# A change to a kernel

A Trainium2 kernel in Tile. Each change is traced through the code before it is run; then its result is given, and at the end why.

## The inputs

From the reference program:

~~~python
D_MODEL = 1024
BATCH = 1
SEQ = 512
DEPTH = 2
N_MIXERS = 2
PLE_DIM = 256
D_FF = 4 * D_MODEL
EPS = 1e-6
HG_KDIM = 128
HG_HEADS = D_MODEL // HG_KDIM
HG_VDIM = D_MODEL // HG_HEADS
HG_QK = HG_HEADS * HG_KDIM
HG_V = HG_HEADS * HG_VDIM
HG_CHUNK = 64
N_HGRN = (DEPTH + 1) // 2
MLA_HEADS = 16
MLA_Q_RANK = 384
MLA_KV_RANK = 256
MLA_NOPE = 128
MLA_ROPE = 64
MLA_V = 128
ROPE_BASE = 10000.0
Q_BLOCK = 128
N_MLA = DEPTH // 2
DEPTH_2 = 1
N_MEM = 256
MIX_WIDTH = D_MODEL
DA_WIDTH = MIX_WIDTH // 2
CV_WIDTH = MIX_WIDTH - DA_WIDTH
DA_HEADS = 4
DA_VDIM = DA_WIDTH // DA_HEADS
DA_QKDIM = DA_VDIM // 2
ROT_DIM = DA_QKDIM // 4
ROPE_THETA = 500000.0
CV_KERNEL = 31
X_HEADS = 4
X_HEAD_DIM = D_MODEL // X_HEADS
D_FF_2 = 2816
FFN_KERNEL = 3
Q_COLS = DA_HEADS * 2 * DA_QKDIM
K_COLS = DA_HEADS * 2 * DA_QKDIM
V_COLS = DA_HEADS * DA_VDIM
CV_COLS = 2 * CV_WIDTH
IN_COLS = Q_COLS + K_COLS + V_COLS + CV_COLS
_drawn_inputs = setup_inputs
def setup_inputs(seed=0):
    out = dict(first_inputs(seed))
    for name, value in second_inputs(seed + 1).items():
        if name != "x":
            out[name + "_2"] = value
    return out
def setup_inputs(seed=0):
    import zlib
    import numpy as np
    out = dict(_drawn_inputs(seed))
    spreads = {}
    factors = {'mla_q_norm': 7.23,
     'norm_mix_g_2': 8.0,
     'lam_q1_2': 8.0,
     'lam_k1_2': 8.0,
     'lam_q2_2': 8.0,
     'lam_k2_2': 8.0,
     'subln_g_2': 8.0,
     'cv_dw_b_2': 8.0,
     'cv_ln_g_2': 8.0,
     'cv_ln_b_2': 8.0,
     'norm_cross_g_2': 8.0,
     'norm_mem_g_2': 8.0,
     'norm_ffn_g_2': 8.0,
     'norm_final_g_2': 2.857}
    for name, (base, spread) in spreads.items():
        noise = np.random.default_rng([zlib.crc32(name.encode()), seed]).standard_normal(out[name].shape)
        drawn = base * np.exp(spread * noise) if base else spread * noise
        out[name] = __import__('jax').numpy.asarray(drawn.astype(out[name].dtype))
    for name, factor in factors.items():
        out[name] = (out[name] * factor).astype(out[name].dtype)
    return out
~~~

## The kernel

This version passes the check below. Parts that the changes do not touch are left out, as marked.

~~~python
from contextlib import ExitStack
import numpy as np
import concourse.bass as bass
import concourse.tile as tile
from concourse import mybir
from concourse._compat import with_exitstack
from concourse.masks import make_identity
F32 = mybir.dt.float32
F32R = mybir.dt.float32r
I32 = mybir.dt.int32
U8 = mybir.dt.uint8
AF = mybir.ActivationFunctionType
ALU = mybir.AluOpType
AX = mybir.AxisListType
MUL, ADD, SUB, MAX = ALU.mult, ALU.add, ALU.subtract, ALU.max
P = 128
S = 512
D = 1024
KT = D // P
NT = S // P
EPS = 1e-6
HALF = [slice(0, 256), slice(256, 512)]
FULL = slice(0, 512)
RSQRT_STEPS = ((0.703952253 * 2.38924456, -0.703952253), (1.5 * (1 + 3.1e-7), -0.5 * (1 + 3.1e-7)))
def rope_constants():
    c = np.zeros((P, 12), np.float32)
    inv = 1.0 / (10000.0 ** (np.arange(0, 64, 2, dtype=np.float64) / 64))
    inv2 = 500000.0 ** (-np.arange(0, 16, 2, dtype=np.float64) / 16)
    for r in range(P):
        c[r, 0] = inv[r % 32]
        c[r, 1] = -1.0 if (r // 32) % 2 == 0 else 1.0
        c[r, 4:12] = inv2
    return c
@with_exitstack
def kernel_body(ctx: ExitStack, tc: tile.TileContext, I: dict, out: bass.AP, stop=None, dump=None):
    nc = tc.nc
    PSUM = bass.MemoryType.PSUM
    def pool(st, name, bufs=1, **kw):
        return st.enter_context(tc.tile_pool(name=name, bufs=bufs, **kw))
# ... lines 40 to 46 stand in the diff
    banks = {}
    bank_st = [None]
    def psum_plan(**plan):
        if bank_st[0] is not None:
            bank_st[0].close()
        bank_st[0] = ExitStack()
        banks.clear()
        for name, bufs in plan.items():
            banks[name] = bank_st[0].enter_context(
                tc.tile_pool(name="ps_" + name, bufs=bufs, space=PSUM, reuse_waits="tile"))
    ctx.callback(lambda: bank_st[0].close())
    psum_plan(mm=6, st=2)
    def phase():
        st = ExitStack()
        return st
    def ppool(st, name, bufs=1, **kw):
        return st.enter_context(tc.tile_pool(name=name, bufs=bufs, reuse_waits="tile", **kw))
    act, dve, pe, dma = nc.scalar, nc.vector, nc.tensor, nc.sync
    def r32(ap):
        return ap.bitcast(F32)
    def bank(name="mm"):
        return banks[name].tile([P, 512], F32, tag=name, name=name)
    def sbank():
# ... lines 70 to 77 stand in the diff
    nc.gpsimd.memset(ones, 1.0)
    ctab = const.tile([P, 12], F32, name="ctab")
    nc.gpsimd.dma_start(out=ctab, in_=I["const"])
    gains = {}
    def load_gains(items, eng=nc.sync):
        n = sum(ap.shape[0] for _, ap in items)
        raw = const.tile([P, P], F32, tag="graw", name="graw", bufs=2)
        r = 0
        for name, ap in items:
            eng.dma_start(out=raw[r:r + ap.shape[0], :], in_=ap)
            r += ap.shape[0]
        ps = sbank()
        pe.transpose(ps[:, :n], raw[:n, :], ident[:n, :n])
# ... lines 91 to 100 left out
    load_gains([("pre_mix_norm", rows(I["pre_mix_norm"]))], dma)
    def gcol(name, i):
        return gains[name][:, i:i + 1]
    def rsqrt_col(ms_ps, n, inv_d, tag="y"):
        ms = small.tile([P, n], F32, tag="ms", name="ms")
        dve.tensor_scalar(ms, ms_ps, inv_d, EPS, op0=MUL, op1=ADD)
        yi = small.tile([P, n], I32, tag="yi", name="yi")
        dve.tensor_scalar(yi, ms.bitcast(I32), -0.5, 0x5F1FFFF9, op0=MUL, op1=ADD)
        y = yi.bitcast(F32)
        for it, (c0, c1) in enumerate(RSQRT_STEPS):
            a = small.tile([P, n], F32, tag="nr_a", name="nr_a")
            dve.scalar_tensor_tensor(a, ms, c1, y, op0=MUL, op1=MUL)
            b = small.tile([P, n], F32, tag="nr_b", name="nr_b")
            dve.tensor_tensor(b, a, y, op=MUL)
            y2 = small.tile([P, n], F32, tag=tag if it else "nr_y", name="nr_y")
            dve.scalar_tensor_tensor(y2, b, c0, y, op0=ADD, op1=MUL)
            y = y2
        return y
    def col_sums(ps, c0, src, t0, nt):
        for i in range(nt):
            pe.matmul(ps[:, c0 + i:c0 + i + 1], lhsT=src[:, (t0 + i) * P:(t0 + i + 1) * P], rhs=ones[:, 0:1],
                      start=True, stop=True)
    def bcast(ps, c0, y, nt, y0=0):
        for i in range(nt):
            pe.matmul(ps[:, c0 + i * P:c0 + (i + 1) * P], lhsT=y[:, y0 + i:y0 + i + 1].to_broadcast([P, P]),
                      rhs=ident, start=True, stop=True)
    def sqacc(acc, src, first, sl, src_sl=None):
        s = src[:, sl if src_sl is None else src_sl]
        if first:
            act.activation(acc[:, sl], s, AF.Square)
        else:
            sq = T()
            act.activation(sq[:, sl], s, AF.Square)
            dve.tensor_tensor(acc[:, sl], acc[:, sl], sq[:, sl], op=ADD)
    def rstd_of(acc, sl, inv_d, tag="y"):
        t0, nt = sl.start // P, (sl.stop - sl.start) // P
        ps = sbank()
        col_sums(ps, 0, acc, t0, nt)
        return rsqrt_col(ps[:, :nt], nt, inv_d, tag)
    def wload(src, eng=None):
        raw = wraw.tile([P, 2048], F32, tag="raw", name="raw")
        shp = src.shape
        n = 1
        for s in shp[1:]:
            n *= s
        v = raw[:, :n]
        if len(shp) == 3:
            v = v.rearrange("p (a b) -> p a b", a=shp[1])
        elif len(shp) == 4:
            v = v.rearrange("p (a b c) -> p a b c", a=shp[1], b=shp[2])
        (eng or dma).dma_start(out=v, in_=src)
        return v
    def wsplit(src):
        a, b = src.shape[1], src.shape[2]
        hi = wsp.tile([P, 1024], F32R, tag="hi", name="hi")
        lo = wsp.tile([P, 1024], F32R, tag="lo", name="lo")
        hv = hi[:, :a * b].rearrange("p (a b) -> p a b", a=a)
        lv = lo[:, :a * b].rearrange("p (a b) -> p a b", a=a)
        act.copy(hv, src)
        dve.tensor_tensor(lv, src, r32(hv), op=SUB)
# ... lines 161 to 163 left out
    def col_units(w, c0, ncols, cw=128):
        v = wview(w)
        kt = v.shape[1]
        per = 2048 // kt
        res = []
        for c in range(c0, c0 + ncols, per):
            n = min(per, c0 + ncols - c)
            raw = wload(v[:, :, c:c + n])
            for u in range(0, n, 1024 // kt):
                un = min(1024 // kt, n - u)
                res.append(wsplit(raw[:, :, u:u + un]))
        return res
    def mm3(ps, a, b, start, stop):
        m = pe.matmul(ps, lhsT=a[0], rhs=b[0], start=start, stop=False)
        pe.matmul(ps, lhsT=a[0], rhs=b[1], start=False, stop=False)
        pe.matmul(ps, lhsT=a[1], rhs=b[0], start=False, stop=stop)
        return m
    def ws(u, k, c=slice(0, 128)):
        return u[0][:, k, c], u[1][:, k, c]
    def xs(x, k, sl=FULL):
        return x[0][k][:, sl], x[1][k][:, sl]
    def split_act(dst, src, sl=FULL, scale=None):
        hi, lo = dst
        if scale is None:
            act.copy(hi[:, sl], src)
            dve.tensor_tensor(lo[:, sl], src, r32(hi[:, sl]), op=SUB)
        else:
            act.activation(hi[:, sl], src, AF.Copy, scale=scale)
            dve.scalar_tensor_tensor(lo[:, sl], src, scale, r32(hi[:, sl]), op0=MUL, op1=SUB)
    def new_x(n=KT):
        return [xtile() for _ in range(n)], [xtile() for _ in range(n)]
    h = []
    h_st = [None]
    def open_h():
        h_st[0] = phase()
        hp = ppool(h_st[0], "hp", 8, side="right")
        h[:] = [hp.tile([P, S], F32, tag="h", name="h") for _ in range(KT)]
    ctx.callback(lambda: h_st[0].close())
    open_h()
    def vtile(tag):
        return vec.tile([P, S], F32, tag=tag, name=tag, bufs=1 if tag == "bc" else 2)
    def done(tag, src, tiles=KT):
        if stop == tag:
            for i in range(tiles):
                dma.dma_start(out=out[i], in_=src[i])
            return True
        return False
    def bc_sbuf(acc, inv_d, dst, sl=FULL, scale=None):
        y = rstd_of(acc, sl, inv_d)
        nt = (sl.stop - sl.start) // P
        ps = sbank()
        bcast(ps, 0, y, nt)
        act.copy(dst[:, sl], ps[:, :nt * P])
        return y
    def post_chain(m, acc, sl, gpost, i0, x, gpre, j0, acc2):
        y = rstd_of(acc, sl, 1.0 / D)
        nt = (sl.stop - sl.start) // P
        ps = sbank()
        bcast(ps, 0, y, nt)
        w = nt * P
        for f in range(KT):
            t = T()
            dve.tensor_tensor(t[:, sl], m[f][:, sl], ps[:, :w], op=MUL)
            dve.scalar_tensor_tensor(h[f][:, sl], t[:, sl], gcol(gpost, i0 + f), h[f][:, sl], op0=MUL, op1=ADD)
            split_act((x[0][f], x[1][f]), h[f][:, sl], sl, None if gpre is None else gcol(gpre, j0 + f))
            if acc2 is not None:
                sqacc(acc2, h[f], f == 0, sl)
    hgw = I["hg_w_in"][0]
    hgv5 = hgw.rearrange("(k p) (b n) -> p b k n", p=P, b=5)
    def hg_units(hd):
        c = slice(hd * P, (hd + 1) * P)
        us = []
        for blk in ((0, 1), (2, 4)):
            raw = wraw.tile([P, 2048], F32, tag="raw", name="raw")
# ... lines 238 to 243 left out
    with ExitStack() as st:
        xin = ppool(st, "xin", 4)
        xt = [xin.tile([P, D], F32, tag="xin", name="xin") for _ in range(NT)]
# ... lines 247 to 262 left out
        for t in range(NT):
            sq = xin.tile([P, D], F32, tag="sqx", name="sqx", bufs=1)
            act.activation(sq, xt[t], AF.Square, accum_out=ms0[:, t:t + 1])
        rs = rsqrt_col(ms0, NT, 1.0 / D)
    st = phase()
# ... lines 268 to 312 left out
    psum_plan(go=1, gu=2, ga=2, st=1, mm=2)
    def hg_v(pr):
        raw = wload(wview(hgw)[:, :, 3072 + pr * 256:3072 + (pr + 1) * 256])
# ... lines 316 to 328 left out
    def hg_proj(hd):
        us = hg_u.pop(hd) if hd in hg_u else hg_units(hd)
        res = []
# ... lines 332 to 356 left out
    def gla(hd):
# ... lines 358 to 431 left out
        sq = T()
# ... lines 433 to 436 left out
        ps = sbank()
        bcast(ps, 0, y, NT)
        yt = xtile(F32)
        dve.tensor_tensor(yt, og, ps, op=MUL)
# ... lines 441 to 460 left out
    xy = new_x()
# ... lines 462 to 464 left out
    psum_plan(mm=6, st=2)
    def sq_tile(sl):
        return T()
    def proj_post(w, x, gpost, i0, gpre, j0, mt, evac, pre):
        acc = vtile("acc")
        units = col_units(w, 0, 512)
        pss = [bank() for _ in range(4)]
# ... lines 472 to 477 left out
        units = col_units(w, 512, 512)
        acc2 = vtile("acc") if gpre is not None else None
        xn = None
        for sl in HALF:
# ... lines 482 to 487 left out
            if xn is None:
                xn = new_x()
# ... lines 490 to 493 left out
    def by_halves(units, x, n):
        pss = [bank() for _ in range(n)]
# ... lines 496 to 503 left out
    def mlp(i, x, acc_in, first_units, pre, mid=None):
        w1, w2 = I["w_mlp_in"][i], I["w_mlp_out"][i]
        w2v = wview(w2)
        with ExitStack() as st:
# ... lines 508 to 512 left out
            def make_u(c, n, ps):
# ... lines 514 to 517 left out
                hi, lo = xtile(), xtile()
# ... lines 519 to 522 left out
            def w1_step(c):
                units = first_units if c == 0 else col_units(w1, c * 512, 512)
                if c == 0:
                    pss = by_halves(units, x, 4)
# ... lines 527 to 535 left out
            def w2_units(c):
                res = []
# ... lines 538 to 541 left out
            def w2_step(c):
                units = w2_units(c)
# ... lines 544 to 560 left out
            units = w2_units(7)
            u = us.pop(7)
            acc = vtile("acc")
            xn = None
            for sl in HALF:
# ... lines 566 to 572 left out
                if xn is None:
                    xn = new_x()
# ... lines 575 to 581 left out
            acc = vtile("acc")
            acc2 = vtile("acc")
# ... lines 584 to 588 left out
            pss = by_halves(units_g, xn, 4)
            for n in range(4):
                gate(n, pss[n], FULL, n == 0)
            units = col_units(wg, 512, 512)
# ... lines 593 to 605 left out
    def ple_e(i, ep):
        wp = wview(I["w_ple_proj"][i])
        pin = wraw.tile([P, 2048], F32, tag="raw", name="raw")
# ... lines 609 to 619 left out
        raw = wload(wp)
        units = [wsplit(raw[:, :, q * 512:(q + 1) * 512]) for q in range(2)]
# ... lines 622 to 633 left out
        x, acc, nxt = proj_post(I["hg_w_out"][0], xy, "post_mix_norm", 0, "pre_mlp_norm", 0, mt, evac_copy,
                                lambda: col_units(I["w_mlp_in"][0], 0, 512))
    if done("mix0", h):
        return
    def mla_in_units():
        wi = wview(I["mla_w_in"][0])
        raw = wload(wi[:, :, 384:640])
        units = [wsplit(raw[:, :, 0:128]), wsplit(raw[:, :, 128:256])]
        raw = wload(wi[:, :, 640:704])
        kr_hi = wsp.tile([P, 1024], F32R, tag="hi", name="hi").rearrange("p (a b) -> p a b", a=8)
        kr_lo = wsp.tile([P, 1024], F32R, tag="lo", name="lo").rearrange("p (a b) -> p a b", a=8)
# ... lines 645 to 684 left out
    x, acc, units = mlp(0, x, acc, nxt, mla_in_units, mla_tables)
# ... lines 686 to 697 left out
    st = phase()
# ... lines 699 to 715 left out
        acc = vtile("acc")
# ... lines 717 to 719 left out
        ps = sbank()
# ... lines 721 to 724 left out
    for sl in HALF:
        lat = []
        for a in range(0, 6, 2):
            pss = [bank(), bank()]
# ... lines 729 to 747 left out
    def wsplit4(src):
        a, b, c = src.shape[1:]
        n = a * b * c
        hi = wsp.tile([P, 1024], F32R, tag="hi", name="hi")
        lo = wsp.tile([P, 1024], F32R, tag="lo", name="lo")
        hv = hi[:, :n].rearrange("p (a b c) -> p a b c", a=a, b=b)
        lv = lo[:, :n].rearrange("p (a b c) -> p a b c", a=a, b=b)
        act.copy(hv, src)
        dve.tensor_tensor(lv, src, r32(hv), op=SUB)
        return hv, lv
    def evac_split(ps, alloc=None):
        a, b = xtile(), xtile()
        split_act((a, b), ps)
        return a, b
    def mla_prep(g):
        raw = wraw.tile([P, 2048], F32, tag="raw", name="raw")
        rv = raw[:, :1152].rearrange("p (k h c) -> p k h c", k=3, h=2)
        dma.dma_start(out=raw[:, :1152].rearrange("p (k n) -> p k n", k=3),
                      in_=wview(I["mla_w_uq"][0])[:, :, g * 384:(g + 1) * 384])
        un = wsplit4(rv[:, :, :, 0:128])
        ur = wsplit4(rv[:, :, :, 128:192])
        raw2 = wload(wukv[:, :, g * 512:(g + 1) * 512])
        uk = wsplit(raw2)
        qst, vs = [], []
        def rope_part():
            ps = sbank()
            for k in range(3):
                mm3(ps, (ur[0][:, k].rearrange("p h c -> p (h c)"), ur[1][:, k].rearrange("p h c -> p (h c)")),
                    xs(cq, k), k == 0, k == 2)
            qr = rope(ps)
            for j in range(2):
                own, oth = slice(64 * j, 64 * j + 64), slice(64 - 64 * j, 128 - 64 * j)
                q = xtile()
                act.copy(q[own, :], qr[own, :])
                dve.tensor_tensor(q[oth, :], qr[own, :], r32(q[own, :]), op=SUB)
                qst.append(q)
        def v_part():
            for b in range(2):
                ps = sbank()
                for tt in range(2):
                    t = 2 * b + tt
                    for k in range(2):
                        hv = uk[0][:, k].rearrange("p (h c) -> p h c", h=2)[:, :, 128:256]
                        lv = uk[1][:, k].rearrange("p (h c) -> p h c", h=2)[:, :, 128:256]
                        mm3(ps[:, tt * 256:(tt + 1) * 256].rearrange("p (h c) -> p h c", h=2),
                            xs(ckv, k, slice(t * P, (t + 1) * P)), (hv, lv), k == 0, k == 1)
                vs.append(evac_split(ps))
        def head_part(j):
            ps = sbank()
            for k in range(2):
                mm3(ps, ws(uk, k, slice(j * 256, j * 256 + 128)), xs(ckv, k), k == 0, k == 1)
            kn = evac_split(ps)
            ps = sbank()
            for k in range(3):
                mm3(ps, (un[0][:, k, j], un[1][:, k, j]), xs(cq, k), k == 0, k == 2)
# ... lines 803 to 805 left out
    psum_plan(st=2, sc=3, pt=2, o=1)
    def mla_attn(hd):
        qn, qs, kn, vs = heads.pop(hd)
        j = hd % 2
        o_ps = bank("o")
        for hf in range(2):
            hi = tp.tile([P, 4, 256], F32R, tag="pt", name="pt")
            lo = tp.tile([P, 4, 256], F32R, tag="pt", name="pt")
            for qq in range(2):
                qb = 2 * hf + qq
                c = slice(qb * P, (qb + 1) * P)
                ps = bank("sc")
                mm3(ps, (qn[0][:, c], qn[1][:, c]), kn, True, False)
                pe.matmul(ps, lhsT=qs[:, c], rhs=krh, start=False, stop=False)
                pe.matmul(ps, lhsT=qs[:, c], rhs=krl, start=False, stop=True)
                mx = small.tile([P, 1], F32, tag="mx", name="mx")
                dve.tensor_reduce(mx, ps, axis=AX.X, op=MAX)
                nb = small.tile([P, 1], F32, tag="nb", name="nb")
                dve.tensor_scalar(nb, mx, -SCALE, None, op0=MUL)
                p_ = pq.tile([P, S], F32, tag="p", name="p")
                sm = small.tile([P, 1], F32, tag="sm", name="sm")
                act.activation(p_, ps, AF.Exp, bias=nb, scale=SCALE, accum_out=sm)
                rc = small.tile([P, 1], F32, tag="rc", name="rc")
                dve.reciprocal(rc, sm)
                dve.tensor_scalar(p_, p_, rc, None, op0=MUL)
                pt = bank("pt")
                for kt in range(4):
                    pe.transpose(pt[:, kt * P:(kt + 1) * P], p_[:, kt * P:(kt + 1) * P], ident)
                ptv = pt.rearrange("p (k q) -> p k q", k=4)
                qc = slice(qq * P, (qq + 1) * P)
                act.copy(hi[:, :, qc], ptv)
                dve.tensor_tensor(lo[:, :, qc], ptv, r32(hi[:, :, qc]), op=SUB)
            for kt in range(4):
                vo = (kt % 2) * 256 + j * P
                v = vs[kt // 2]
                mm3(o_ps[:, HALF[hf]], (v[0][:, vo:vo + P], v[1][:, vo:vo + P]), (hi[:, kt, :], lo[:, kt, :]),
                    kt == 0, kt == 3)
        o = op_.tile([P, S], F32, tag="oT", name="oT")
        act.copy(o, o_ps)
# ... lines 845 to 861 left out
    st.close()
    trig_st.close()
    if done("mlao", oT, 16):
        stA.close()
        return
    psum_plan(mm=6, st=2)
    wov = wview(I["mla_w_o"][0])
    st = phase()
    mp = ppool(st, "mp1", 8)
    mt = [mp.tile([P, S], F32, tag="m", name="m") for _ in range(KT)]
    xo = new_x()
    for k in range(8):
        split_act((xo[0][k], xo[1][k]), oT[k])
    for c in range(4):
        raw = wload(wov[:, 0:8, c * 256:(c + 1) * 256])
        for n in range(2):
            u = wsplit(raw[:, :, n * P:(n + 1) * P])
            ps = bank()
            for k in range(8):
                mm3(ps, ws(u, k), xs(xo, k), k == 0, k == 7)
            act.copy(mt[2 * c + n], ps)
    xo = new_x()
    for k in range(8):
        split_act((xo[0][k], xo[1][k]), oT[8 + k])
    stA.close()
# ... lines 887 to 889 left out
    def evac_add(dst, ps, n, sl):
        dve.tensor_tensor(dst[:, sl], dst[:, sl], ps, op=ADD)
    x, acc, nxt = proj_post(I["mla_w_o"][0][1024:2048], xo, "post_mix_norm", 8, "pre_mlp_norm", 8, mt, evac_add,
                            lambda: col_units(I["w_mlp_in"][1], 0, 512))
    st.close()
    if done("mix1", h):
        return
    w2iv = wview(I["w_in_2"][0])
    def u_units(jj):
        res = []
        for base in (1536, 2048):
            raw = wload(w2iv[:, :, base + jj * 256:base + (jj + 1) * 256])
            res.append([wsplit(raw[:, :, n * P:(n + 1) * P]) for n in range(2)])
        return [res[0][0], res[1][0], res[0][1], res[1][1]]
    x, acc, units = mlp(1, x, acc, nxt, lambda: u_units(0))
    if x is None:
# ... lines 906 to 916 stand in the diff
    lamv = msk.tile([P, 4, 64], F32, name="lamv")
    for j, n in enumerate(("lam_q1_2", "lam_k1_2", "lam_q2_2", "lam_k2_2")):
        nc.gpsimd.dma_start(out=lamv[:, j, :], in_=I[n][0:1, :].to_broadcast([P, 64]))
    lpair = lamv.rearrange("p (a b) d -> p a b d", b=2)
    dve.tensor_tensor(lpair[:, :, 0, :], lpair[:, :, 0, :], lpair[:, :, 1, :], op=MUL)
    lsum2 = small.tile([P, 2], F32, tag="lsum2", name="lsum2")
    dve.tensor_reduce(lsum2, lpair[:, :, 0, :], axis=AX.X, op=ADD)
    act.activation(lsum2, lsum2, AF.Exp)
    lam = msk.tile([P, 1], F32, name="lam")
    LAM_INIT = 0.8 - 0.6
    dve.tensor_scalar(lam, lsum2[:, 0:1], lsum2[:, 1:2], LAM_INIT, op0=SUB, op1=ADD)
    gsub = msk.tile([P, 1], F32, name="gsub")
    dve.tensor_scalar(gsub, gains["subln_g_2"], 1.0 - LAM_INIT, None, op0=MUL)
    posi = small.tile([P, NT], I32, tag="posi", name="posi")
    nc.gpsimd.dma_start(out=posi, in_=I["positions_2"][0].rearrange("(t p) -> p t", p=P))
    posf = small.tile([P, NT], F32, tag="posf", name="posf")
    dve.tensor_copy(posf, posi)
    ang2 = msk.tile([P, NT, 8], F32, name="ang2")
    cos2 = msk.tile([P, NT, 8], F32, name="cos2")
    sin2 = msk.tile([P, NT, 8], F32, name="sin2")
    scr2 = msk.tile([P, NT, 8], F32, name="scr2")
    for t in range(NT):
# ... lines 939 to 946 left out
    conv = []
    cw = gains["cv_dw_w_2"]
    def gate_conv(j, ps1, ps2):
        t1 = pp.tile([P, S], F32, tag="p", name="t1")
        dve.tensor_tensor(t1, ps1, bc, op=MUL)
        t2 = pp.tile([P, S], F32, tag="p", name="t2")
        dve.tensor_tensor(t2, ps2, bc, op=MUL)
        act.activation(t2, t2, AF.Sigmoid)
        c = cp.tile([P, S + 30], F32, tag="c", name="c")
# ... lines 956 to 958 left out
    def conv_taps(j, k0, k1):
        c = cpad[j]
        if k0 == 0:
            conv.append(cvp.tile([P, S], F32, tag="cv", name="cv"))
            act.activation(conv[j], c[:, 0:S], AF.Identity, scale=cw[:, j:j + 1], bias=gcol("cv_dw_b_2", j))
            k0 = 1
        for k in range(k0, k1):
            dve.scalar_tensor_tensor(conv[j], c[:, k:k + S], cw[:, 4 * k + j:4 * k + j + 1], conv[j], op0=MUL, op1=ADD)
    for jj in range(2):
        pss = by_halves(units if jj == 0 else u_units(jj), x, 4)
        for n in range(2):
            gate_conv(2 * jj + n, pss[2 * n], pss[2 * n + 1])
    def tok_proj(c0):
        pss = [bank() for _ in range(NT)]
        for q in range(2):
            raw = wload(w2iv[:, 4 * q:4 * q + 4, c0:c0 + 512])
            for uu in range(2):
                u = wsplit(raw[:, 2 * uu:2 * uu + 2, :])
                for kk in range(2):
                    k = 4 * q + 2 * uu + kk
# ... lines 979 to 988 stand in the diff
            cb = cos2[:, t:t + 1, :].to_broadcast([P, 8, 8])
            sb = sin2[:, t:t + 1, :].to_broadcast([P, 8, 8])
            r = [sp2.tile([P, 8, 8], F32, tag=f"r{n}", name=f"r{n}") for n in range(4)]
            g = nc.gpsimd
            g.tensor_tensor(r[0], t1, cb, op=MUL)
            g.tensor_tensor(r[1], t2, sb, op=MUL)
            g.tensor_tensor(r[2], t2, cb, op=MUL)
# ... lines 996 to 1024 stand in the diff
            rc = small.tile([P, 2], F32, tag="rc2", name="rc2")
            sm = small.tile([P, 2], F32, tag="sm2", name="sm2")
# ... lines 1027 to 1033 stand in the diff
                dve.tensor_reduce(mx, ps[:, :n], axis=AX.X, op=MAX)
                nb = small.tile([P, 1], F32, tag="nb", name="nb")
                dve.tensor_scalar(nb, mx, -0.125, None, op0=MUL)
                p_ = pp.tile([P, S], F32, tag="p", name="p")
                act.activation(p_[:, :n], ps[:, :n], AF.Exp, bias=nb, scale=0.125, accum_out=sm[:, c:c + 1])
                ps_.append(p_)
            dve.reciprocal(rc, sm)
            dve.tensor_tensor(rc[:, 1:2], rc[:, 1:2], lam, op=MUL)
# ... lines 1042 to 1062 stand in the diff
        act.activation(og, o, AF.Copy, scale=gsub)
        y = rstd_of(sq, FULL, 1.0 / 128)
# ... lines 1065 to 1155 stand in the diff
    def mxs(k, sl):
        o = 256 * (k % 2)
        return mx_[0][k // 2][:, o + sl.start:o + sl.stop], mx_[1][k // 2][:, o + sl.start:o + sl.stop]
    def kvtile():
        return kvp.tile([P, S], F32R, tag="kv", name="kv")
    for hh in range(4):
        us = col_units(I["w_ckv_2"][0], hh * 256, 256)
        ps = bank()
        for e in range(2):
            for k in range(KT):
                mm3(ps[:, HALF[e]], ws(us[e], k), mxs(k, HALF[0]), k == 0, k == KT - 1)
        t = T()
        dve.tensor_tensor(t.rearrange("p (e m) -> p e m", e=2), ps.rearrange("p (e m) -> p e m", e=2),
                          mbc[:, 0:256].rearrange("p (e m) -> p e m", e=1).to_broadcast([P, 2, 256]), op=MUL)
        a, b = kvtile(), kvtile()
        split_act((a, b), t)
        mk.append((a, b))
    wckv = wview(I["w_ckv_2"][0])
    for c in range(2):
        pss = [bank(), bank()]
        for q in range(2):
            raw = wload(wckv[:, 4 * q:4 * q + 4, 1024 + c * 512:1024 + (c + 1) * 512])
            for uu in range(2):
                u = wsplit(raw[:, 2 * uu:2 * uu + 2, :])
                for kk in range(2):
                    k = 4 * q + 2 * uu + kk
# ... lines 1182 to 1195 stand in the diff
        for k in range(KT):
            for n in range(4):
                mm3(pss[n], ws(units[n], k), xs(x, k), k == 0, k == KT - 1)
        if q == 0:
            bc = vtile("bc")
            bc_sbuf(acc, 1.0 / D, bc)
# ... lines 1202 to 1212 stand in the diff
        os_ = [bank(), bank()]
        for hf in range(2):
            ps = sbank()
            for qq in range(2):
                c = slice((2 * hf + qq) * P, (2 * hf + qq + 1) * P)
                for e in range(2):
                    mm3(ps[:, HALF[qq]], xs(qx, 2 * hh + e, c), (mk[hh][0][:, HALF[e]], mk[hh][1][:, HALF[e]]),
                        e == 0, e == 1)
            mx = small.tile([P, 2], F32, tag="mx2", name="mx2")
            dve.tensor_reduce(mx, ps.rearrange("p (q m) -> p q m", q=2), axis=AX.X, op=MAX)
            nb = small.tile([P, 2], F32, tag="nb2", name="nb2")
            dve.tensor_scalar(nb, mx, -1.0 / 16, None, op0=MUL)
            sm = small.tile([P, 2], F32, tag="sm2", name="sm2")
            p_ = pp.tile([P, S], F32, tag="p", name="p")
            for qq in range(2):
                act.activation(p_[:, HALF[qq]], ps[:, HALF[qq]], AF.Exp, bias=nb[:, qq:qq + 1], scale=1.0 / 16,
                               accum_out=sm[:, qq:qq + 1])
            rc = small.tile([P, 2], F32, tag="rc2", name="rc2")
            dve.reciprocal(rc, sm)
            for qq in range(2):
                dve.tensor_scalar(p_[:, HALF[qq]], p_[:, HALF[qq]], rc[:, qq:qq + 1], None, op0=MUL)
            pt = bank()
            for qq in range(2):
                for m_ in range(2):
                    pe.transpose(pt[:, m_ * 256 + qq * P:m_ * 256 + (qq + 1) * P],
                                 p_[:, qq * 256 + m_ * P:qq * 256 + (m_ + 1) * P], ident)
            a, b = T(F32R), T(F32R)
            split_act((a, b), pt)
            for e in range(2):
                for m_ in range(2):
                    v = mv[2 * (hh // 2) + m_]
                    o = (hh % 2) * 256 + e * P
# ... lines 1245 to 1259 stand in the diff
    fp = ppool(st, "fp", 6)
    bc = vtile("bc")
    fw = [gains["ffn_tap0"], gains["ffn_tap1"], gains["ffn_tap2"]]
    wupv = wview(I["w_up_2"][0])
    wdv = wview(I["w_down_2"][0])
    zs = {}
    def ffn_conv(ch, ps):
        u = fp.tile([P, S + 2], F32, tag="u", name="u")
        nc.gpsimd.memset(u[:, 0:2], 0.0)
        dve.tensor_tensor(u[:, 2:], ps, bc, op=MUL)
        y = T()
        act.activation(y, u[:, 2:], AF.Copy, scale=fw[2][:, ch:ch + 1])
        for k in (1, 0):
            dve.scalar_tensor_tensor(y, u[:, k:k + S], fw[k][:, ch:ch + 1], y, op0=MUL, op1=ADD)
        return y
    def up_tile(j, pa, pb):
        a = ffn_conv(j, pa)
        act.activation(a, a, AF.Silu)
        b = ffn_conv(22 + j, pb)
        dve.tensor_tensor(a, a, b, op=MUL)
        hi, lo = xtile(), xtile()
        split_act((hi, lo), a)
        zs[j] = (hi, lo)
    def up_step(jj):
        us = []
        for base in (0, 2816):
            raw = wload(wupv[:, :, base + jj * 256:base + (jj + 1) * 256])
            us.append([wsplit(raw[:, :, n * P:(n + 1) * P]) for n in range(2)])
        if jj == 0:
            pss = [[bank() for _ in range(2)] for _ in range(2)]
            for k in range(KT):
                for n in range(2):
                    for ab in range(2):
                        mm3(pss[n][ab], ws(us[ab][n], k), xs(x, k), k == 0, k == KT - 1)
            bc_sbuf(acc, 1.0 / D, bc)
            for n in range(2):
                up_tile(n, *pss[n])
            return
        for n in range(2):
            ps = []
            for ab in range(2):
                b = bank()
                for k in range(KT):
                    mm3(b, ws(us[ab][n], k), xs(x, k), k == 0, k == KT - 1)
                ps.append(b)
            up_tile(2 * jj + n, *ps)
    def down_units(g, nk):
        cols = 1024 // nk
        res = []
        for q in range(512 * nk * 2 // 2048):
            w = 2048 // nk
            raw = wload(wdv[:, 4 * g:4 * g + nk, q * w:(q + 1) * w])
            res += [wsplit(raw[:, :, u * cols:(u + 1) * cols]) for u in range(2)]
        return res, cols // P
    def down_step(g, nk):
        units, per = down_units(g, nk)
        z = ([zs[4 * g + k][0] for k in range(nk)], [zs[4 * g + k][1] for k in range(nk)])
        for n in range(KT):
            ps = bank()
            for k in range(nk):
                mm3(ps, ws(units[n // per], k, slice((n % per) * P, (n % per + 1) * P)), xs(z, k), k == 0, k == nk - 1)
            dve.tensor_tensor(h[n], h[n], ps, op=ADD)
# ... lines 1322 to 1325 left out
    units, per = down_units(5, 2)
    z = ([zs[20][0], zs[21][0]], [zs[20][1], zs[21][1]])
    acc = vtile("acc")
    st.close()
    st = phase()
    outp = ppool(st, "outp", 4)
    for sl in HALF:
        for n in range(KT):
            ps = bank()
            for k in range(2):
                mm3(ps[:, 0:256], ws(units[n // per], k, slice((n % per) * P, (n % per + 1) * P)), xs(z, k, sl),
                    k == 0, k == 1)
            dve.tensor_tensor(h[n][:, sl], h[n][:, sl], ps[:, 0:256], op=ADD)
            sqacc(acc, h[n], n == 0, sl)
            act.activation(h[n][:, sl], h[n][:, sl], AF.Copy, scale=gcol("norm_final_g_2", n))
        y = rstd_of(acc, sl, 1.0 / D, tag="yf")
        for i in range(2):
            t = sl.start // P + i
            ot = outp.tile([P, D], F32, tag="o", name="o")
            for q in range(2):
                ps = bank()
                for f in range(4):
                    pe.transpose(ps[:, f * P:(f + 1) * P], h[4 * q + f][:, t * P:(t + 1) * P], ident)
                act.activation(ot[:, q * 512:(q + 1) * 512], ps, AF.Copy, scale=y[:, i:i + 1])
            dma.dma_start(out=out[0, t * P:(t + 1) * P, :], in_=ot)
    st.close()
_IN_ORDER = [
    "x", "p", "positions", "pre_mix_norm", "post_mix_norm", "pre_mlp_norm", "post_mlp_norm", "w_mlp_in", "w_mlp_out",
    "w_ple_proj", "w_ple_gate", "ple_norm", "hg_lb_logits", "hg_w_in", "hg_o_norm", "hg_w_out", "mla_w_in",
    "mla_q_norm", "mla_w_uq", "mla_kv_norm", "mla_w_ukv", "mla_w_o", "mem_2", "positions_2", "norm_mix_g_2", "w_in_2",
    "lam_q1_2", "lam_k1_2", "lam_q2_2", "lam_k2_2", "subln_g_2", "cv_dw_w_2", "cv_dw_b_2", "cv_ln_g_2", "cv_ln_b_2",
    "w_out_2", "norm_cross_g_2", "norm_mem_g_2", "w_cq_2", "w_ckv_2", "w_co_2", "norm_ffn_g_2", "w_up_2",
    "ffn_dw_w_2", "w_down_2", "norm_final_g_2",
]
_OUTS = [((1, S, D), "float32")]
def kernel(**inputs):
# ... lines 1362 to 1366 left out
    for name, a in named:
        arrays[f"in_{name}_dram"] = a
        aps[name] = nc.dram_tensor(f"in_{name}_dram", a.shape, mybir.dt.from_np(a.dtype), kind="ExternalInput").ap()
# ... lines 1370 to 1374 left out
~~~

## The check

Each version is built for the chip and then run in the instruction-level simulator with its race detector on. The run must end, and the outputs must be finite and agree with the reference within bounds. A version can fail by a data race, a semaphore race, a deadlock, NaN or inf, wrong values, a read of memory that it has not written, or a refusal by the build. The simulator fills memory that was never written with NaN and refuses most reads of bytes that still belong to an earlier tile. Tile gives a tile its slot at its first write; tiles of one tag take their slots in the order in which the code first writes them, while other ready work may be reordered; a deadlock over slots is found when the kernel is built.

## Change 1, to the kernel above

~~~diff
--- before.py
+++ after.py
@@ -40,7 +40,7 @@
     const = pool(ctx, "const")
     wraw = pool(ctx, "wraw", 2)
     wsp = pool(ctx, "wsp", 6)
-    xp = pool(ctx, "xp", 32)
+    xp = pool(ctx, "xp", 1)
     vec = pool(ctx, "vec", 2)
     tmp = pool(ctx, "tmp", 4)
     small = pool(ctx, "small", 4)
@@ -70,8 +70,12 @@
         return bank("st")
     def T(dtype=F32):
         return tmp.tile([P, 512], dtype, tag="t", name="t")
-    def xtile(dtype=F32R):
-        return xp.tile([P, 512], dtype, tag="x", name="x")
+    x_next = [0]
+    def xtile(dtype=F32R, slot=None):
+        if slot is None:
+            slot = x_next[0]
+            x_next[0] += 1
+        return xp.tile([P, 512], dtype, tag=f"x{slot % 32}", name="x")
     ident = const.tile([P, P], F32, name="ident")
     make_identity(nc, ident)
     ones = const.tile([P, 2], F32, name="ones")
@@ -906,11 +910,13 @@
         return
     if done("ple1", h):
         return
+    stc = phase()
+    kvp = ppool(stc, "kvp", 8)
     st = phase()
     cp = ppool(st, "cp", 4)
     cvp = ppool(st, "cvp", 4)
-    pp = ppool(st, "pp", 6)
-    sp2 = ppool(st, "sp2", 4)
+    pp = ppool(st, "pp", 3)
+    sp2 = ppool(st, "sp2", 2)
     msk = ppool(st, "msk", 1)
     bc = vtile("bc")
     rs = bc_sbuf(acc, 1.0 / D, bc)
@@ -979,10 +985,18 @@
                     for t in range(NT):
                         mm3(pss[t], xs(x, k, slice(t * P, (t + 1) * P)), ws(u, kk, FULL), k == 0, k == KT - 1)
         return pss
-    def roped(pss):
+    slots1 = range(x_next[0], x_next[0] + 16)
+    slots0 = range(x_next[0] - 16, x_next[0])
+    x_next[0] += 16
+    def at0(i, dtype=F32R):
+        return xtile(dtype, slots0[i])
+    def at1(i, dtype=F32R):
+        return xtile(dtype, slots1[i])
+    def roped(pss, o):
         toks = []
         for t in range(NT):
-            q = pp.tile([P, S], F32, tag="p", name="q")
+            q = at1(t, F32)
+            toks.append(q)
             act.activation(q, pss[t], AF.Copy, scale=rs[:, t:t + 1])
             qv = q.rearrange("p (c d) -> p c d", d=64)
             t1, t2 = qv[:, :, 0:8], qv[:, :, 8:16]
@@ -996,29 +1010,24 @@
             g.tensor_tensor(r[3], t1, sb, op=MUL)
             g.tensor_tensor(t1, r[0], r[1], op=SUB)
             g.tensor_tensor(t2, r[2], r[3], op=ADD)
-            toks.append(q)
         res = []
         for j in range(4):
             ps = bank()
             for t in range(NT):
                 pe.transpose(ps[:, t * P:(t + 1) * P], toks[t][:, j * P:(j + 1) * P], ident)
-            o = xtile(F32)
-            act.copy(o, ps)
-            res.append(o)
+            res.append(at1(o + j, F32))
+            act.copy(res[j], ps)
         return res
-    kTt = roped(tok_proj(512))
-    qTt = roped(tok_proj(0))
-    conv_taps(0, 0, 31)
+    kTt = roped(tok_proj(512), 4)
+    qTt = roped(tok_proj(0), 8)
     vps = tok_proj(1024)
-    vtok = []
+    vtok = [at1(12 + t, F32) for t in range(NT)]
     for t in range(NT):
-        a, b = xtile(), xtile()
-        split_act((a, b), vps[t], FULL, rs[:, t:t + 1])
-        vtok.append((a, b))
+        act.activation(vtok[t], vps[t], AF.Copy, scale=rs[:, t:t + 1])
+    psum_plan(s=2, at=1, o=1, mm=2, st=2)
     xy = ([], [])
     def diff_head(j):
-        AT = {0: (bank(), 0), 1: (bank(), 0), 2: (bank(), 0)}
-        AT[3] = (AT[1][0], 384)
+        at = [at1(t, F32) for t in range(NT)]
         for i in range(NT):
             n = (i + 1) * P
             qb = slice(i * P, n)
@@ -1027,7 +1036,7 @@
             ps_ = []
             for c in range(2):
                 rr = slice(64 * c, 64 * c + 64)
-                ps = sbank()
+                ps = bank("s")
                 pe.matmul(ps[:, :n], lhsT=qTt[j][rr, qb], rhs=kTt[j][rr, :n], start=True, stop=True)
                 dve.tensor_tensor(ps[:, qb], ps[:, qb], neg, op=ADD)
                 mx = small.tile([P, 1], F32, tag="mx", name="mx")
@@ -1042,21 +1051,15 @@
             dve.tensor_scalar(ps_[1][:, :n], ps_[1][:, :n], rc[:, 1:2], None, op0=MUL)
             a = ps_[0]
             dve.scalar_tensor_tensor(a[:, :n], a[:, :n], rc[:, 0:1], ps_[1][:, :n], op0=MUL, op1=SUB)
+            b = bank("at")
             for kb in range(i + 1):
-                b, o = AT[kb]
-                o += (i - kb) * P
-                pe.transpose(b[:, o:o + P], a[:, kb * P:(kb + 1) * P], ident)
-        at = []
-        for b, w in ((AT[0][0], 512), (AT[1][0], 512), (AT[2][0], 256)):
-            hi, lo = xtile(), xtile()
-            split_act((hi[:, :w], lo[:, :w]), b[:, :w], slice(0, w))
-            at.append((hi, lo))
-        at.append(at[1])
-        o = bank()
+                pe.transpose(b[:, kb * P:(kb + 1) * P], a[:, kb * P:(kb + 1) * P], ident)
+            for kb in range(i + 1):
+                act.copy(at[kb][:, qb], b[:, kb * P:(kb + 1) * P])
+        o = bank("o")
         for kb in range(4):
-            w, off = S - kb * P, AT[kb][1]
-            mm3(o[:, kb * P:S], (vtok[kb][0][:, j * P:(j + 1) * P], vtok[kb][1][:, j * P:(j + 1) * P]),
-                (at[kb][0][:, off:off + w], at[kb][1][:, off:off + w]), kb == 0, kb == 3)
+            pe.matmul(o[:, kb * P:S], lhsT=vtok[kb][:, j * P:(j + 1) * P], rhs=at[kb][:, kb * P:S], start=(kb == 0),
+                      stop=(kb == 3))
         sq = T()
         act.activation(sq, o, AF.Square)
         og = T()
@@ -1065,91 +1068,22 @@
         ps = sbank()
         bcast(ps, 0, y, NT)
         dve.tensor_tensor(og, og, ps, op=MUL)
-        a, b = xtile(), xtile()
+        a, b = at1(4 + j), at1(8 + j)
         split_act((a, b), og)
         xy[0].append(a)
         xy[1].append(b)
     for j in range(4):
         diff_head(j)
-        if j < 3:
-            conv_taps(j + 1, 0, 31)
-    def tile_sums(tiles):
-        ps = sbank()
-        for t in range(NT):
-            for j, c in enumerate(tiles):
-                pe.matmul(ps[:, t:t + 1], lhsT=c[:, t * P:(t + 1) * P], rhs=ones[:, 0:1], start=(j == 0),
-                          stop=(j == len(tiles) - 1))
-        return ps
-    ps = tile_sums(conv)
-    mu = small.tile([P, NT], F32, tag="mu", name="mu")
-    dve.tensor_scalar(mu, ps[:, :NT], 1.0 / 512, None, op0=MUL)
-    ps = sbank()
-    bcast(ps, 0, mu, NT)
-    sqs = []
-    for j in range(4):
-        dve.tensor_tensor(conv[j], conv[j], ps, op=SUB)
-        sq = pp.tile([P, S], F32, tag="p", name="sq")
-        act.activation(sq, conv[j], AF.Square)
-        sqs.append(sq)
-    ps = tile_sums(sqs)
-    y = rsqrt_col(ps[:, :NT], NT, 1.0 / 512)
-    ps = sbank()
-    bcast(ps, 0, y, NT)
-    for j in range(4):
-        dve.tensor_tensor(conv[j], conv[j], ps, op=MUL)
-        act.activation(conv[j], conv[j], AF.Silu, scale=gcol("cv_ln_g_2", j), bias=gcol("cv_ln_b_2", j))
-        a, b = xtile(), xtile()
-        split_act((a, b), conv[j])
-        xy[0].append(a)
-        xy[1].append(b)
-    st.close()
-    if stop == "y2":
-        with ExitStack() as s9:
-            q9 = ppool(s9, "q9", 8)
-            yy = []
-            for k in range(8):
-                t = q9.tile([P, S], F32, tag="q9", name="q9")
-                dve.tensor_tensor(t, r32(xy[0][k]), r32(xy[1][k]), op=ADD)
-                yy.append(t)
-            done("y2", yy)
-        return
-    def proj_residual(w, xin, gname, kt_order=range(KT)):
-        acc = vtile("acc")
-        xn = ([], [])
-        for q in range(2):
-            units = col_units(w, q * 512, 512)
-            pss = [bank() for _ in range(4)]
-            for k in range(KT):
-                for n in range(4):
-                    mm3(pss[n], ws(units[n], k), xs(xin, k), k == 0, k == KT - 1)
-            for n in range(4):
-                f = 4 * q + n
-                dve.tensor_tensor(h[f], h[f], pss[n], op=ADD)
-                a, b = xtile(), xtile()
-                split_act((a, b), h[f], FULL, gcol(gname, f))
-                xn[0].append(a)
-                xn[1].append(b)
-                sqacc(acc, h[f], f == 0, FULL)
-        return xn, acc
-    stc = phase()
-    kvp = ppool(stc, "kvp", 16)
-    st = phase()
-    minp = ppool(st, "minp", 2)
     macc = vtile("acc")
-    min_ = []
-    for t in range(2):
-        m_ = minp.tile([P, D], F32, tag="min", name="min")
-        nc.gpsimd.dma_start(out=m_, in_=I["mem_2"][0, t * P:(t + 1) * P, :])
-        min_.append(m_)
-    mx_ = ([xtile() for _ in range(4)], [xtile() for _ in range(4)])
+    mraw = wload(I["mem_2"][0].rearrange("(t p) d -> p t d", p=P))
+    mx_ = ([at0(f) for f in range(4)], [at0(4 + f) for f in range(4)])
     for f in range(KT):
         ps = sbank()
         for t in range(2):
-            pe.transpose(ps[:, t * P:(t + 1) * P], min_[t][:, f * P:(f + 1) * P], ident)
+            pe.transpose(ps[:, t * P:(t + 1) * P], mraw[:, t, f * P:(f + 1) * P], ident)
         o = HALF[f % 2]
         split_act((mx_[0][f // 2], mx_[1][f // 2]), ps[:, 0:256], o, gcol("norm_mem_g_2", f))
         sqacc(macc, ps, f == 0, HALF[0])
-    st.close()
     mbc = T()
     mrs = bc_sbuf(macc, 1.0 / D, mbc, HALF[0])
     mk, mv = [], []
@@ -1182,14 +1116,74 @@
                     for t in range(2):
                         mm3(pss[t], mxs(k, slice(t * P, (t + 1) * P)), ws(u, kk, FULL), k == 0, k == KT - 1)
         for t in range(2):
-            a, b = kvtile(), kvtile()
+            a, b = at0(8 + len(mv)), at0(12 + len(mv))
             split_act((a, b), pss[t], FULL, mrs[:, t:t + 1])
             mv.append((a, b))
-    x, acc = proj_residual(I["w_out_2"][0], xy, "norm_cross_g_2")
+    for j in range(4):
+        conv_taps(j, 0, 31)
+    def tile_sums(tiles):
+        ps = sbank()
+        for t in range(NT):
+            for j, c in enumerate(tiles):
+                pe.matmul(ps[:, t:t + 1], lhsT=c[:, t * P:(t + 1) * P], rhs=ones[:, 0:1], start=(j == 0),
+                          stop=(j == len(tiles) - 1))
+        return ps
+    ps = tile_sums(conv)
+    mu = small.tile([P, NT], F32, tag="mu", name="mu")
+    dve.tensor_scalar(mu, ps[:, :NT], 1.0 / 512, None, op0=MUL)
+    ps = sbank()
+    bcast(ps, 0, mu, NT)
+    sqs = []
+    for j in range(4):
+        dve.tensor_tensor(conv[j], conv[j], ps, op=SUB)
+        sq = T()
+        act.activation(sq, conv[j], AF.Square)
+        sqs.append(sq)
+    ps = tile_sums(sqs)
+    y = rsqrt_col(ps[:, :NT], NT, 1.0 / 512)
+    ps = sbank()
+    bcast(ps, 0, y, NT)
+    for j in range(4):
+        dve.tensor_tensor(conv[j], conv[j], ps, op=MUL)
+        act.activation(conv[j], conv[j], AF.Silu, scale=gcol("cv_ln_g_2", j), bias=gcol("cv_ln_b_2", j))
+        a, b = at1(j), at1(12 + j)
+        split_act((a, b), conv[j])
+        xy[0].append(a)
+        xy[1].append(b)
+    st.close()
+    psum_plan(mm=6, st=2)
+    if stop == "y2":
+        with ExitStack() as s9:
+            q9 = ppool(s9, "q9", 8)
+            yy = []
+            for k in range(8):
+                t = q9.tile([P, S], F32, tag="q9", name="q9")
+                dve.tensor_tensor(t, r32(xy[0][k]), r32(xy[1][k]), op=ADD)
+                yy.append(t)
+            done("y2", yy)
+        stc.close()
+        return
+    def proj_residual(w, xin, gname, xn):
+        acc = vtile("acc")
+        for q in range(2):
+            units = col_units(w, q * 512, 512)
+            pss = [bank() for _ in range(4)]
+            for k in range(KT):
+                for n in range(4):
+                    mm3(pss[n], ws(units[n], k), xs(xin, k), k == 0, k == KT - 1)
+            for n in range(4):
+                f = 4 * q + n
+                dve.tensor_tensor(h[f], h[f], pss[n], op=ADD)
+                split_act((xn[0][f], xn[1][f]), h[f], FULL, gcol(gname, f))
+                sqacc(acc, h[f], f == 0, FULL)
+        return acc
+    xnp = ppool(stc, "xnp", 8)
+    x = ([at0(f) for f in range(KT)], [xnp.tile([P, S], F32R, tag="xn", name="xn") for _ in range(KT)])
+    acc = proj_residual(I["w_out_2"][0], xy, "norm_cross_g_2", x)
     if done("mix2", h):
         stc.close()
         return
-    qx = ([], [])
+    qx = ([at1(f) for f in range(KT)], [at1(8 + f) for f in range(KT)])
     for q in range(2):
         units = col_units(I["w_cq_2"][0], q * 512, 512)
         pss = [bank() for _ in range(4)]
@@ -1202,11 +1196,8 @@
         for n in range(4):
             t = T()
             dve.tensor_tensor(t, pss[n], bc, op=MUL)
-            a, b = xtile(), xtile()
-            split_act((a, b), t)
-            qx[0].append(a)
-            qx[1].append(b)
-    xo = ([], [])
+            split_act((qx[0][4 * q + n], qx[1][4 * q + n]), t)
+    xo = ([at0(f) for f in range(KT)], [xnp.tile([P, S], F32R, tag="xn", name="xn") for _ in range(KT)])
     st = phase()
     pp = ppool(st, "pp2", 2)
     def cross_head(hh):
@@ -1245,15 +1236,13 @@
                     mm3(os_[e][:, HALF[hf]], (v[0][:, o:o + P], v[1][:, o:o + P]),
                         (a[:, HALF[m_]], b[:, HALF[m_]]), m_ == 0, m_ == 1)
         for e in range(2):
-            a, b = xtile(), xtile()
-            split_act((a, b), os_[e])
-            xo[0].append(a)
-            xo[1].append(b)
+            split_act((xo[0][2 * hh + e], xo[1][2 * hh + e]), os_[e])
     for hh in range(4):
         cross_head(hh)
     st.close()
+    x = ([at1(f) for f in range(KT)], [at1(8 + f) for f in range(KT)])
+    acc = proj_residual(I["w_co_2"][0], xo, "norm_ffn_g_2", x)
     stc.close()
-    x, acc = proj_residual(I["w_co_2"][0], xo, "norm_ffn_g_2")
     if done("cross", h):
         return
     st = phase()
~~~

### Trace

Step 1. The hunks in order.
- `xp` goes from one tag with 32 slots to bufs=1. `xtile` now names tags `x0`..`x31` from `x_next`, or takes an explicit slot.
- `kvp` (8 slots) opens early in `stc`; `pp` goes 6 to 3 and `sp2` 4 to 2.
- `slots0`/`slots1`, `at0`/`at1` appear. `roped` places its tokens and outputs in `at1`. `vtok` becomes four plain F32 tiles.
- `psum_plan(s=2, at=1, o=1, mm=2, st=2)`; the scores, transposes and output of `diff_head` move to banks `s`, `at`, `o`. Its matmul is now a single F32 `pe.matmul` per `kb`.
- The memory path comes before the convolution, loads `mem_2` through `wload`, and keeps `mx_` and `mv` in `at0`.
- Conv taps and the layer norm move after it; `sq` comes from `T()`.
- `proj_residual` writes a given `xn`; `xnp` (8) opens; `qx`, `xo` and `x` take fixed slots; `stc.close()` moves.

Step 2. New PSUM plan: 2+1+1+2+2 = 8 banks, which fits. With `mm`=2, `roped` and `tok_proj` (four banks) still run under the earlier `mm=6`. After the plan, the `hh` loop holds one `bank()` and the `c` loop holds `[bank(), bank()]`, two. `psum_plan(mm=6, st=2)` returns before `proj_residual` takes four. No slot shortage here.

Step 3. `diff_head` slots. Could `at1(4 + j)` overwrite a kT still needed? `kTt` sits in 4..7 and `qTt` in 8..11. Head 0 writes 4 and 8 after its own reads of `kTt[0]`, `qTt[0]`; head 3 writes 7 and 11 likewise, and no later head reads index j again. `at` uses 0..3: the tokens of the second `roped` are last read by its transposes, and each head's `at` is last read by its four matmuls before the next head's first write.

Step 4. Coverage of `at`. For i=0, b gets block 0 and at[0][:, 0:128] is written; for i=3, kb=0..3 write columns 384:512. The matmul for kb reads `at[kb][:, kb * P:S]`, and at[kb] is written for every i ≥ kb, so every byte read is written. The kb=0 matmul has start over 512 columns, and kb=3 adds 128 columns. It is one accumulation group in its own bank, which satisfies the PSUM page's zero-region rule. The copies out of `at` and the transposes all touch PSUM from ScalarE and TensorE, which is allowed.

Step 5. Pools. `pp`=3: `gate_conv` holds t1 and t2; `diff_head` holds two `p_`. The convolution's sqs are four `T()` on `tmp`=4, with `mbc` last read in the `hh` loop, so four are free. `mraw` is [128, 2, 1024] = 2048 elements, exactly the `raw` tile. `kvp`: `mk` takes 4 pairs = 8 slots. `mv` has 4 pairs: at0(8..11) and at0(12..15). `mx_` uses 0..7. They do not overlap. `xnp`: `xo`'s eight lo tiles follow the lo half of `x`, whose last reader is the `w_cq_2` product, ahead of `cross_head`. These close.

Step 6. The first hunk also governs every plain `xtile()` earlier in the kernel, not just the rewritten region. Question: does anything live longer than 32 allocations? Formerly tag "x" had 32 slots, and a new tile could take any released one. Now allocation n is tied to tag n%32 with one slot, so allocation n+32 can be written only after allocation n is released, that is after all of its accessors.

Step 7. Follow `mlp(0, x, acc, nxt, ...)`. `proj_post` makes `xn = new_x()`: 16 xtiles, say allocations a..a+15. `make_u(c, n, ps)` has `hi, lo = xtile(), xtile()`. `w1_step(c)` takes `col_units(w1, c * 512, 512)`, which yields four column groups, and `by_halves(units, x, 4)` shows four outputs for c=0. So each chunk takes 8 xtiles. `us.pop(7)` and `w2_units(7)` show chunks 0..7, and 4096/512 = 8 agrees.

Step 8. Run it by tags relative to a. c=0 takes offsets 16..23, c=1 takes 24..31, and c=2 takes 32..39, which are the tags of `x[0][0]`..`x[0][7]`. Are those still needed? The input projection of chunks 3..7 must contract all eight k-tiles of x. The inner lines 527 to 535 are left out, but chunk c's units are columns of `w_mlp_in`, [1024, 4096], and x is the only input passed for them; `mid` and `pre` serve other work. So `x[0][0]` is read until chunk 7. In the old pool, x (16) plus two chunks of u (16) fill 32 slots, and chunk 2 takes the slots freed by chunk 0's u. The one-tag form permitted that; the numbered form does not.

Step 9. Can the scheduler escape by running chunks 3..7 first? Chunk 2's hi tile 0 waits for the release of `x[0][0]`, which waits for chunk 7's matmuls. Chunks 3..7 need 20 `mm` banks from a six-bank tag, taken in code order, and the banks are freed only by the evacuation in `make_u`. That evacuation ends in the blocked u tiles, with at most four `t` tiles as buffer. The weight tiles `hi`/`lo` are also only 6 deep each. So chunk 7 cannot be reached: the u write waits for chunk 7, and chunk 7 waits for the u write. It is a cycle over slots, independent of timing.

Step 10. Is it a stale read instead of a wait? Tile makes a release that depends on all accessors, including those traced after the new tile, so the new first write is withheld and the bytes are never overwritten early. The result is a deadlock found at build, not a read of another tile's data.

Step 11. The same pattern recurs. In the MLA section `mla_prep` makes 2 + 4 + 4 visible xtiles or more per pair while reading `cq`, `ckv`; where those two are allocated is left out. At the end, `x` occupies all 16 of `slots1`, and `up_tile` for j=0..21 takes 44 xtiles from `x_next`. The first 16 land on `slots0`; the next, at j=8, lands on `x[0][0]`, read by `up_step` until jj=10. `zs[0]` also waits for its down step. That cycle stands by itself from printed lines, as `xs(x, k)` is in every `up_step`.

Step 12. Weighing. The rewritten mixer and cross-attention slots hold up in the checks made. The certain fault is the modulo-32 tag with one slot, met first in `mlp` (or possibly in unseen HGRN lines, with the same nature) and again in `up_tile`. It occurs on every schedule and ahead of any simulation. The forecast is a deadlock over slots found when the kernel is built.

Verdict before the run: it deadlocks (chance of passing: 7 in 100).

### Result

The version deadlocked.

~~~text
DeadlockException: Deadlock detected!
Tile x_3143 (needed by I-3159, InstTensorCopy from kernel.py::192) is waiting for a slot of tag 'x24' of pool 'xp' (bufs=1); all of that tag's slots are held by x_851.
Tile x_1389 (needed by I-1390, InstTensorTensor from kernel.py::345) is waiting for a slot of tag 'x0' of pool 'xp' (bufs=1); all of that tag's slots are held by x_108.
Tile x_1416 (needed by I-1417, InstTensorTensor from kernel.py::345) is waiting for a slot of tag 'x1' of pool 'xp' (bufs=1); all of that tag's slots are held by x_109.
Tile hi_1992 (needed by I-1994, InstTensorCopy from kernel.py::163) is waiting for a slot of tag 'hi' (without tag= or offset=, a tile's tag is its name) of pool 'wsp' (bufs=6); all of that tag's slots are held by hi_1585, hi_1589, hi_1596, hi_1600, hi_1719, hi_1723.
Tile mm_1604 (needed by I-1605, InstMatmult from kernel.py::181) is waiting for a slot of tag 'mm' (without tag= or offset=, a tile's tag is its name) of pool 'ps_mm' (bufs=2); all of that tag's slots are held by mm_1364, mm_1391.
Tile raw_2283 (needed by I-2284, InstDMACopy from kernel.py::244) is waiting for a slot of tag 'raw' (without tag= or offset=, a tile's tag is its name) of pool 'wraw' (bufs=2); all of that tag's slots are held by raw_1989, raw_2000.
If the tiles on a line above must be live at the same time, raise bufs= for their tag or give some of them another tag.
  line 1360, in kernel: with tile.TileContext(nc) as tc:
~~~

## Trying a fix

Steps 6 and 12 found it, with the unseen HGRN lines met first: x_1389 waits for x0 held by x_108, x_1416 for x1 held by x_109, x_3143 for x24 held by x_851. Numbered single-slot tags set it off; a shared tag of 32 lifts it.

~~~diff
--- before.py
+++ after.py
@@ -41,5 +41,5 @@
     wraw = pool(ctx, "wraw", 2)
     wsp = pool(ctx, "wsp", 6)
-    xp = pool(ctx, "xp", 1)
+    xp = pool(ctx, "xp", 32)
     vec = pool(ctx, "vec", 2)
     tmp = pool(ctx, "tmp", 4)
@@ -71,10 +71,6 @@
     def T(dtype=F32):
         return tmp.tile([P, 512], dtype, tag="t", name="t")
-    x_next = [0]
-    def xtile(dtype=F32R, slot=None):
-        if slot is None:
-            slot = x_next[0]
-            x_next[0] += 1
-        return xp.tile([P, 512], dtype, tag=f"x{slot % 32}", name="x")
+    def xtile(dtype=F32R):
+        return xp.tile([P, 512], dtype, tag="x", name="x")
     ident = const.tile([P, P], F32, name="ident")
     make_identity(nc, ident)
@@ -986,11 +982,8 @@
                         mm3(pss[t], xs(x, k, slice(t * P, (t + 1) * P)), ws(u, kk, FULL), k == 0, k == KT - 1)
         return pss
-    slots1 = range(x_next[0], x_next[0] + 16)
-    slots0 = range(x_next[0] - 16, x_next[0])
-    x_next[0] += 16
     def at0(i, dtype=F32R):
-        return xtile(dtype, slots0[i])
+        return xtile(dtype)
     def at1(i, dtype=F32R):
-        return xtile(dtype, slots1[i])
+        return xtile(dtype)
     def roped(pss, o):
         toks = []
~~~

Any released slot now serves the next first write, as in the passing kernel. The new risk is the count in the rewritten part: `xy` 16, `mv` 8 and the hi half of `x` 8 make 32; `mv`, `qx` and the hi half of `xo` make 32 again. Both just fit in code order. The space of `xp` is unchanged; `kvp` opened early leaves SBUF tight, and the left-out lines could hide a second fault. A pass is likely. Chance of passing: 85 in 100.

The patched version passed the check.

The run confirms that one tag of 32 slots clears the deadlock and that the peak counts fit; the patched version was not run on a chip. The three edits ran together, so none is proven alone. It cures the fault and gives up the fixed placement: the index passed to `at0` and `at1` now chooses nothing. That the HGRN lines come first is read from a line number in left-out code. The lines that make `x_108` and `x_109`, and the HGRN lines that may still read them, are left out too, so the loop of waits around them is not printed.

## Why change 1 failed

The rule is in the message ("all of that tag's slots are held by") and in the language's slot sharing per tag: a tile may take only a slot of its own tag. With one slot per number, a tile waits for one particular earlier tile although other slots may be free. Before the change, the single tag `x` with 32 slots protected these lines: a new tile took any released slot, so the order of release did not have to match the numbering.

On a chip. The build stops while the instructions are being ordered, so no program exists and nothing reaches a chip.

The trace in hindsight. Step 6 decided it: allocation n+32 waits for allocation n. The place was missed: step 8 followed `mlp`, while the message puts a block already in the HGRN phase, which step 12 only allowed for as "possibly in unseen HGRN lines". Step 9's count of 20 `mm` banks is right: chunks 3..7 are five, at four banks each. Step 11's "at j=8, lands on `x[0][0]`" holds: that x takes explicit `slots1` and `x_next` stands 16 past their start, so j=0..7 take the `slots0` tags and j=8 reaches it. Steps 8 and 9 rested on left-out lines. The patched version has neither modulo cycle.

To carry over. When a many-slot tag is replaced by numbered one-slot tags, check every caller of the allocator, including untouched phases, for tiles that outlive one full round of the numbering. Such a tile only delays the newer one, unless its remaining uses wait in turn for the newer one, directly or through other slots.
